# A change to a kernel

A Trainium2 kernel in Tile. Each change is traced through the code before it is run; then its result is given, and at the end why.

## The inputs

From the reference program:

~~~python
D_MODEL = 1024
BATCH = 1
SEQ = 1024
DEPTH = 1
N_ATTN_HEADS = 8
HEAD_DIM = 64
ATTN_WIDTH = N_ATTN_HEADS * HEAD_DIM
N_CONV_GROUPS = 8
CONV_GROUP_DIM = 64
CONV_WIDTH = N_CONV_GROUPS * CONV_GROUP_DIM
CONV_KSIZE = 3
D_FF = 2816
Q_BLOCK = 128
N_SUBLAYERS = 3
N_MOD = 3
EPS = 1e-6
FFN_RES_WEIGHT = 0.5
MIX_IN_WIDTH = 3 * CONV_WIDTH + 3 * ATTN_WIDTH + 2 * D_MODEL
kernel_name = "hybrid_shortconv_stickbreaking_macaron_block"
_drawn_inputs = setup_inputs
def setup_inputs(seed: int = 0) -> dict:
    key = jax.random.key(seed)
    ks = jax.random.split(key, 24)
    f32 = jnp.float32
    L, D = DEPTH, D_MODEL
    def nrm(k, shape, s):
        return jax.random.normal(k, shape, f32) * s
    return {
        "x": nrm(ks[0], (BATCH, SEQ, D), 1.0),
        "c": nrm(ks[1], (BATCH, D), 1.0),
        "w_ada": nrm(ks[2], (L, D, N_SUBLAYERS * N_MOD * D), 0.5 * D ** -0.5),
        "b_ada": nrm(ks[3], (L, N_SUBLAYERS * N_MOD * D), 0.02),
        "norm1_g": 1.0 + nrm(ks[4], (L, D), 0.02),
        "ffn1_w_gu": nrm(ks[5], (L, D, 2 * D_FF), D ** -0.5),
        "ffn1_w_down": nrm(ks[6], (L, D_FF, D), D_FF ** -0.5),
        "norm2_g": 1.0 + nrm(ks[7], (L, D), 0.02),
        "w_mix_in": nrm(ks[8], (L, D, MIX_IN_WIDTH), D ** -0.5),
        "b_merge": nrm(ks[9], (L, 2, D), 0.02),
        "conv_w": nrm(ks[10], (L, CONV_KSIZE, CONV_WIDTH), CONV_KSIZE ** -0.5),
        "w_conv_out": nrm(ks[11], (L, CONV_WIDTH, D), CONV_WIDTH ** -0.5),
        "w_attn_out": nrm(ks[12], (L, ATTN_WIDTH, D), ATTN_WIDTH ** -0.5),
        "w_out": nrm(ks[13], (L, D, D), D ** -0.5),
        "norm3_g": 1.0 + nrm(ks[14], (L, D), 0.02),
        "ffn2_w_gu": nrm(ks[15], (L, D, 2 * D_FF), D ** -0.5),
        "ffn2_w_down": nrm(ks[16], (L, D_FF, D), D_FF ** -0.5),
        "final_g": 1.0 + nrm(ks[17], (D,), 0.02),
    }
def setup_inputs(seed=0):
    import zlib
    import numpy as np
    out = dict(_drawn_inputs(seed))
    spreads = {}
    factors = {'norm1_g': 8.0,
     'norm2_g': 7.217,
     'b_merge': 8.0,
     'norm3_g': 64.0,
     'final_g': 8.093,
     'w_attn_out': 3.04}
    for name, (base, spread) in spreads.items():
        noise = np.random.default_rng([zlib.crc32(name.encode()), seed]).standard_normal(out[name].shape)
        drawn = base * np.exp(spread * noise) if base else spread * noise
        out[name] = __import__('jax').numpy.asarray(drawn.astype(out[name].dtype))
    for name, factor in factors.items():
        out[name] = (out[name] * factor).astype(out[name].dtype)
    return out
~~~

## The kernel

This version passes the check below.

~~~python
from contextlib import ExitStack
import concourse.bass as bass
import concourse.tile as tile
from concourse import mybir
from concourse._compat import with_exitstack
F32 = mybir.dt.float32
F32R = mybir.dt.float32r
AF = mybir.ActivationFunctionType
ALU = mybir.AluOpType
P = 128
T = 1024
D = 1024
KT = D // P
HALF = 512
FF = 2816
NF = FF // P
NH = 8
EPS = 1e-6
NEG = -1.0e30
C_BADA, C_N1, C_N2, C_N3, C_FG, C_BM, C_CW, C_END = 0, 72, 80, 88, 96, 104, 120, 132
BANKS = {"za": 2, "fb": 3, "dn": 2, "st": 1}
PAGES = {"R": 8, "U": 16, "H": 8, "WR": 3, "WS": 11}
GB_PLAN = (2, 0, 1, 0, 1, 0, 2, 2)
LNEXP = "natural_log_exp_and_others"
def hcols(h):
    return slice(h * HALF, (h + 1) * HALF)
@with_exitstack
def block_kernel(
    ctx: ExitStack,
    tc: tile.TileContext,
    xT: bass.AP,
    c_row: bass.AP,
    vecs: bass.AP,
    w_ada: bass.AP,
    w_gu1: bass.AP,
    w_dn1: bass.AP,
    w_mix: bass.AP,
    w_v: bass.AP,
    w_co: bass.AP,
    w_ao: bass.AP,
    w_o: bass.AP,
    w_gu2: bass.AP,
    w_dn2: bass.AP,
    outT: bass.AP,
    stages: int = 9,
):
    nc = tc.nc
    dma = nc.sync.dma_start
    act = nc.scalar.activation
    cp = ctx.enter_context(tc.tile_pool(name="cp", bufs=1))
    big = ctx.enter_context(tc.tile_pool(name="big", bufs=8))
    tp = ctx.enter_context(tc.tile_pool(name="tp", bufs=2))
    ps = ctx.enter_context(tc.tile_pool(name="ps", bufs=1, space=bass.MemoryType.PSUM))
    dram = ctx.enter_context(tc.tile_pool(name="dram", bufs=1, space=bass.MemoryType.DRAM))
    def page(tag, name, dt=F32):
        return big.tile([P, T], dt, tag=tag, bufs=PAGES[tag], name=name)
    def bank(tag, name):
        return ps.tile([P, HALF], F32, tag=tag, bufs=BANKS[tag], name=name)
    def tmp(tag, name, dt=F32):
        return tp.tile([P, HALF], dt, tag=tag, bufs=2, name=name)
    def split(raw, name, tag="WS", lo=nc.vector):
        wh = page(tag, f"{name}h", F32R)
        wl = page(tag, f"{name}l", F32R)
        nc.scalar.copy(out=wh, in_=raw)
        lo.tensor_tensor(out=wl, in0=raw, in1=wh.bitcast(F32), op=ALU.subtract)
        return wh, wl
    def load_split(src, name, tag="WS", lo=nc.vector):
        raw = page("WR", f"{name}r")
        dma(out=raw, in_=src)
        return split(raw, name, tag, lo)
    def put_split(hi, lo, c, src):
        nc.scalar.copy(out=hi[:, c], in_=src)
        nc.vector.tensor_sub(out=lo[:, c], in0=src, in1=hi[:, c].bitcast(F32))
    def prod(out, terms, first=True, last=True):
        n = len(terms)
        for i, (l, r) in enumerate(terms):
            nc.tensor.matmul(out, l, r, start=first and i == 0, stop=last and i == n - 1)
    def term(whl, idx, uhl, cols):
        hi, lo = whl
        uh, ul = uhl
        w = slice(idx * P, (idx + 1) * P)
        return [(hi[:, w], uh[:, cols]), (hi[:, w], ul[:, cols]), (lo[:, w], uh[:, cols])]
    def terms(whl, idx, uhls, cols):
        return [t for kt, uhl in enumerate(uhls) for t in term(whl, idx + kt, uhl, cols)]
    act_last = {}
    def act_table(name, after):
        with tc.issue_after(after):
            return nc.scalar.preload_act_table_set(name).ins
    R = []
    for kt in range(KT):
        r = page("R", f"x{kt}")
        dma(out=r, in_=xT[kt])
        R.append(r)
    cb = page("WS", "cb")
    dma(out=cb, in_=c_row.to_broadcast([P, D]))
    vec = cp.tile([P, C_END], F32, name="vec")
    dma(out=vec, in_=vecs)
    ident = cp.tile([P, P], F32, name="ident")
    nc.gpsimd.memset(ident, 1.0)
    nc.gpsimd.affine_select(out=ident, in_=ident, pattern=[[-1, P]], compare_op=ALU.is_equal,
                            fill=0.0, base=0, channel_multiplier=1)
    onesd = cp.tile([P, P], F32, name="onesd")
    nc.gpsimd.memset(onesd, 1.0 / D)
    epsb = cp.tile([P, 1], F32, name="epsb")
    nc.gpsimd.memset(epsb, EPS)
    act_last["silu"] = act(out=cb, in_=cb, func=AF.Silu).ins
    mods = [cp.tile([P, KT], F32, name=f"mod{m}") for m in range(9)]
    def ada_block(m, nb, tag, queue, on_pool):
        w = page(tag, f"wa{m}_{nb}")
        queue(out=w, in_=w_ada[m * KT + nb])
        acc = mods[m][:, nb:nb + 1]
        if on_pool:
            act_last["pool"] = nc.gpsimd.tensor_tensor(out=w, in0=w, in1=cb, op=ALU.mult).ins
            act(out=w, in_=w, func=AF.Identity, accum_out=acc)
        else:
            nc.vector.scalar_tensor_tensor(out=w, in0=w, scalar=1.0, in1=cb, op0=ALU.mult, op1=ALU.mult,
                                           accum_out=acc)
    def ada_bias(m, c=slice(0, KT)):
        nc.vector.tensor_add(out=mods[m][:, c], in0=mods[m][:, c],
                             in1=vec[:, C_BADA + 8 * m + c.start:C_BADA + 8 * m + c.stop])
    def scale_gain(a, m, gcol, c=slice(0, KT)):
        nc.vector.scalar_tensor_tensor(out=a[:, c], in0=mods[m][:, c], scalar=1.0,
                                       in1=vec[:, gcol + c.start:gcol + c.stop], op0=ALU.add, op1=ALU.mult)
    gain = [cp.tile([P, KT], F32, name=f"gain{s}") for s in range(3)]
    def ada(m):
        for nb in range(KT):
            ada_block(m, nb, "WS", nc.gpsimd.dma_start, nb % 2 == 1)
        ada_bias(m)
        if m % 3 == 1:
            scale_gain(gain[m // 3], m, (C_N1, C_N2, C_N3)[m // 3])
        if m in (2, 8):
            nc.vector.tensor_scalar_mul(out=mods[m], in0=mods[m], scalar1=0.5)
    def ssq(acc, kt, c, nm):
        if kt == 0:
            act(out=acc[:, c], in_=R[kt][:, c], func=AF.Square)
        else:
            s = tmp("sg", f"sq{nm}")
            act(out=s, in_=R[kt][:, c], func=AF.Square)
            nc.vector.tensor_add(out=acc[:, c], in0=acc[:, c], in1=s)
    def rstd(acc, h, nm):
        c = hcols(h)
        v = bank("st", f"nv{nm}")
        prod(v, [(onesd, acc[:, c])])
        y = tmp("ot", f"ny{nm}")
        a = tmp("ah", f"na{nm}")
        if "lnexp" not in act_last or act_last["lnexp"][0] is not act_last["silu"]:
            act_last["lnexp"] = (act_last["silu"], act_table(LNEXP, act_last["silu"]))
        with tc.issue_after(act_last["lnexp"][1]):
            act(out=a, in_=v, func=AF.Ln, bias=epsb, scale=1.0)
            act_last["rstd"] = act(out=y, in_=a, func=AF.Exp, scale=-0.5).ins
        nc.vector.scalar_tensor_tensor(out=a, in0=v, scalar=EPS, in1=y, op0=ALU.add, op1=ALU.mult)
        nc.vector.scalar_tensor_tensor(out=a, in0=a, scalar=-0.5, in1=y, op0=ALU.mult, op1=ALU.mult)
        nc.vector.scalar_tensor_tensor(out=y, in0=a, scalar=1.5, in1=y, op0=ALU.add, op1=ALU.mult)
        return y
    def new_u(nm):
        return [(page("U", f"uh{nm}{kt}", F32R), page("U", f"ul{nm}{kt}", F32R)) for kt in range(KT)]
    def modulate(u, y, h, kt, a, b, nm):
        c = hcols(h)
        t = tmp("hf", f"md{nm}{kt}{h}")
        nc.vector.scalar_tensor_tensor(out=t, in0=R[kt][:, c], scalar=a[:, kt:kt + 1], in1=y,
                                       op0=ALU.mult, op1=ALU.mult)
        hi, lo = u[kt]
        act(out=hi[:, c], in_=t, func=AF.Identity, bias=b[:, kt:kt + 1], scale=1.0)
        nc.vector.scalar_tensor_tensor(out=lo[:, c], in0=t, scalar=b[:, kt:kt + 1],
                                       in1=hi[:, c].bitcast(F32), op0=ALU.add, op1=ALU.subtract)
    class Ffn:
        def __init__(self, u, w_gu, w_dn, gate, nm, tag):
            self.tag = tag
            self.u, self.w_gu, self.w_dn, self.gate, self.nm = u, w_gu, w_dn, gate, nm
            self.hs, self.w = {}, {}
        def load(self, f):
            n = self.nm
            self.w[f] = (load_split(self.w_gu[f], f"{n}g{f}"), load_split(self.w_gu[NF + f], f"{n}u{f}"))
        def glu(self, f, h, bg, bu):
            n = self.nm
            if f not in self.hs:
                self.hs[f] = (page(self.tag, f"{n}hh{f}", F32R), page(self.tag, f"{n}hl{f}", F32R))
            s = tmp("sg", f"{n}sg{f}{h}")
            act_last["silu"] = act(out=s, in_=bg, func=AF.Silu).ins
            t = tmp("hf", f"{n}hf{f}{h}")
            nc.vector.tensor_mul(out=t, in0=s, in1=bu)
            put_split(*self.hs[f], hcols(h), t)
        def gu(self, f, h):
            n = self.nm
            bg = bank("za", f"{n}bg{f}{h}")
            bu = bank("fb", f"{n}bu{f}{h}")
            prod(bg, terms(self.w[f][0], 0, self.u, hcols(h)))
            prod(bu, terms(self.w[f][1], 0, self.u, hcols(h)))
            self.glu(f, h, bg, bu)
        def load_down(self, fs):
            self.wd = [load_split(self.w_dn[f], f"{self.nm}d{f}") for f in fs]
        def down(self, fs, h, tail=None):
            c = hcols(h)
            for dt in range(KT):
                b = bank("dn", f"{self.nm}dn{fs[0]}{dt}{h}")
                prod(b, [t for w, f in zip(self.wd, fs) for t in term(w, dt, self.hs[f], c)])
                nc.vector.scalar_tensor_tensor(out=R[dt][:, c], in0=b, scalar=self.gate[:, dt:dt + 1],
                                               in1=R[dt][:, c], op0=ALU.mult, op1=ALU.add)
                if tail:
                    tail(dt, h)
        def down_wide(self, fs, h, tail):
            c = hcols(h)
            tags = ["dn", "dn", "fb", "fb", "fb", "za", "za"]
            bs = [bank(t, f"{self.nm}dw{dt}") for dt, t in enumerate(tags)]
            for dt, b in enumerate(bs):
                prod(b, term(self.wd[0], dt, self.hs[fs[0]], c), last=False)
            for dt in range(KT):
                t = term(self.wd[1], dt, self.hs[fs[1]], c)
                if dt < len(bs):
                    b = bs[dt]
                    prod(b, t, first=False)
                else:
                    b = bank("dn", f"{self.nm}dw{dt}")
                    prod(b, term(self.wd[0], dt, self.hs[fs[0]], c) + t)
                nc.vector.scalar_tensor_tensor(out=R[dt][:, c], in0=b, scalar=self.gate[:, dt:dt + 1],
                                               in1=R[dt][:, c], op0=ALU.mult, op1=ALU.add)
                tail(dt, h)
        def run(self, start, hooks, done):
            for f in range(start, NF - 1):
                self.load(f)
                for h in range(2):
                    self.gu(f, h)
                for m in hooks.get(f, ()):
                    ada(m)
                if f >= 2 and f % 2 == 0:
                    self.load_down((f - 2, f - 1))
                    for h in range(2):
                        self.down((f - 2, f - 1), h)
            f = NF - 1
            self.load(f)
            acc = page("WS", f"{self.nm}acc")
            def tail(dt, h):
                ssq(acc, dt, hcols(h), f"{self.nm}{dt}{h}")
            for h in range(2):
                self.gu(f, h)
                if h == 0:
                    self.load_down((f - 1, f))
                    self.down((f - 1, f), h, tail)
                else:
                    self.down_wide((f - 1, f), h, tail)
                done(acc, h)
    acc = page("WS", "acc_a")
    for kt in range(KT):
        if kt == 0:
            act(out=acc, in_=R[kt], func=AF.Square)
        else:
            s = page("WS", f"sqa{kt}")
            act(out=s, in_=R[kt], func=AF.Square)
            nc.vector.tensor_add(out=acc, in0=acc, in1=s)
    ys = [rstd(acc, h, f"a{h}") for h in range(2)]
    u1 = new_u("a")
    f1 = Ffn(u1, w_gu1, w_dn1, mods[2], "f", "H")
    b0 = {("g", 0, h): bank("za", f"sg0{h}") for h in range(2)}
    b0.update({("u", 0, h): bank("fb", f"su0{h}") for h in range(2)})
    b0.update({("g", 1, 0): bank("fb", "sg10"), ("g", 1, 1): bank("dn", "sg11")})
    sw = {}
    for kt in range(KT):
        one = slice(kt, kt + 1)
        ada_block(0, kt, "H", dma, True)
        ada_block(1, kt, "H", dma, False)
        if kt < 4:
            k = (("g", 0), ("u", 0), ("g", 1), ("u", 1))[kt]
            sw[k] = load_split(w_gu1[k[1] + (NF if k[0] == "u" else 0)], f"s{k[0]}{k[1]}", lo=nc.gpsimd)
        ada_bias(0, one)
        ada_bias(1, one)
        scale_gain(gain[0], 1, C_N1, one)
        for h in range(2):
            modulate(u1, ys[h], h, kt, gain[0], mods[0], "a")
    for kt in range(KT):
        for (w, f, h), b in b0.items():
            prod(b, term(sw[w, f], kt, u1[kt], hcols(h)), kt == 0, kt == KT - 1)
    for h in range(2):
        f1.glu(0, h, b0["g", 0, h], b0["u", 0, h])
    for h in range(2):
        bu = bank("dn", f"su1{h}")
        prod(bu, terms(sw["u", 1], 0, u1, hcols(h)))
        f1.glu(1, h, b0["g", 1, h], bu)
    with tc.issue_after(act_last["pool"]):
        ada(2)
    def final(acc, h):
        y = rstd(acc, h, f"fin{h}")
        c = hcols(h)
        for kt in range(KT):
            if kt % 2 == 0:
                fo = page("WS", f"fo{kt}{h}")
            t = fo[:, hcols(kt % 2)]
            nc.vector.scalar_tensor_tensor(out=t, in0=R[kt][:, c], scalar=vec[:, C_FG + kt:C_FG + kt + 1],
                                           in1=y, op0=ALU.mult, op1=ALU.mult)
            dma(out=outT[kt, :, c], in_=t)
    u2 = []
    def norm2(acc, h):
        y = rstd(acc, h, f"b{h}")
        if h == 0:
            u2.extend(new_u("b"))
        for kt in range(KT):
            modulate(u2, y, h, kt, gain[1], mods[3], "b")
    f1.run(2, {4: (3,), 6: (4,), 8: (5,), 10: (6,), 12: (7,), 14: (8,)}, final if stages == 1 else norm2)
    if stages == 1:
        return
    res_d = dram.tile([KT, P, T], F32, name="res_d")
    m1_d = dram.tile([KT, P, T], F32, name="m1_d")
    gb_d = dram.tile([KT, P, T], F32, name="gb_d")
    o_d = dram.tile([4, P, T], F32, name="o_d")
    store = nc.gpsimd.dma_start
    for kt in range(KT):
        store(out=res_d[kt], in_=R[kt])
    wv = [load_split(w_v[i], f"wv{i}") for i in range(4)]
    V = []
    for q in range(2):
        js = range(4 * q, 4 * q + 4)
        bs = [bank("za" if j % 4 < 2 else "fb", f"bv{j}") for j in js]
        for kt in range(KT):
            wh, wl = wv[kt // 2]
            wc = hcols(kt % 2)
            uh, ul = u2[kt]
            for j, b in zip(js, bs):
                c = slice(j * P, (j + 1) * P)
                prod(b, [(uh[:, c], wh[:, wc]), (uh[:, c], wl[:, wc]), (ul[:, c], wh[:, wc])],
                     kt == 0, kt == KT - 1)
        for j, b in zip(js, bs):
            v = page("H", f"V{j}", F32R)
            vv = v.rearrange("p (h s d) -> p h s d", h=NH, s=2)
            bb = b.rearrange("p (h d) -> p h d", h=NH)
            nc.scalar.copy(out=vv[:, :, 0, :], in_=bb)
            nc.vector.tensor_sub(out=vv[:, :, 1, :], in0=bb, in1=vv[:, :, 0, :].bitcast(F32))
            V.append(v)
    cv = []
    for ft in range(4):
        wx = load_split(w_mix[8 + ft], f"wx{ft}")
        wc_ = load_split(w_mix[4 + ft], f"wc{ft}")
        wb = load_split(w_mix[ft], f"wb{ft}")
        ch = page("R", f"cvh{ft}", F32R)
        cl = page("R", f"cvl{ft}", F32R)
        vt = page("WS", f"cvv{ft}")
        for h in range(2):
            c = hcols(h)
            o = h * HALF
            bx = bank("za", f"bx{ft}{h}")
            prod(bx, terms(wx, 0, u2, c))
            xs = tmp("sg", f"xs{ft}{h}")
            nc.scalar.copy(out=xs, in_=bx)
            bc = bank("fb", f"bc{ft}{h}")
            prod(bc, terms(wc_, 0, u2, c))
            nc.vector.tensor_mul(out=vt[:, c], in0=xs, in1=bc)
            bb = bank("za", f"bb{ft}{h}")
            prod(bb, terms(wb, 0, u2, c))
            y = tmp("hf", f"cy{ft}{h}")
            for d in range(3):
                w = vec[:, C_CW + 4 * (2 - d) + ft:C_CW + 4 * (2 - d) + ft + 1]
                if d == 0:
                    nc.vector.tensor_scalar_mul(out=y, in0=vt[:, c], scalar1=w)
                else:
                    s = d if h == 0 else 0
                    nc.vector.scalar_tensor_tensor(out=y[:, s:], in0=vt[:, o + s - d:o + HALF - d], scalar=w,
                                                   in1=y[:, s:], op0=ALU.mult, op1=ALU.add)
            nc.vector.tensor_mul(out=y, in0=y, in1=bb)
            put_split(ch, cl, c, y)
        cv.append((ch, cl))
    wco = None
    for n in range(KT):
        wg = load_split(w_mix[24 + n], f"wga{n}")
        if n % 2 == 0:
            wco = load_split(w_co[n // 2], f"wco{n}")
        for h in range(2):
            c = hcols(h)
            b = bank("za", f"bga{n}{h}")
            prod(b, terms(wg, 0, u2, c))
            s = tmp("sg", f"sga{n}{h}")
            act_last["ga"] = act(out=s, in_=b, func=AF.Sigmoid, bias=vec[:, C_BM + n:C_BM + n + 1],
                                 scale=1.0).ins
            b2 = bank("dn", f"bya{n}{h}")
            prod(b2, terms(wco, 4 * (n % 2), cv, c))
            m = tmp("hf", f"m1{n}{h}")
            nc.vector.tensor_mul(out=m, in0=s, in1=b2)
            store(out=m1_d[n, :, c], in_=m)
    lnexp = act_table(LNEXP, act_last["ga"])
    qk = {}
    def qk_fill(p):
        wq = load_split(w_mix[12 + p], f"wq{p}")
        yield
        qr, kr = qk[p] = (page("R", f"qr{p}"), page("R", f"kr{p}"))
        wk = None
        for h in range(2):
            b = bank("fb", f"bq{p}{h}")
            prod(b, terms(wq, 0, u2, hcols(h)))
            nc.scalar.mul(out=qr[:, hcols(h)], in_=b, mul=0.125)
            if h == 0:
                wk = load_split(w_mix[16 + p], f"wk{p}")
            yield
        for h in range(2):
            b = bank("fb", f"bk{p}{h}")
            prod(b, terms(wk, 0, u2, hcols(h)))
            nc.scalar.copy(out=kr[:, hcols(h)], in_=b)
            yield
    def gb_fill(n):
        wg = load_split(w_mix[32 + n], f"wgb{n}")
        yield
        for h in range(2):
            b = bank("fb", f"bgb{n}{h}")
            prod(b, terms(wg, 0, u2, hcols(h)))
            g = tmp("ot", f"gb{n}{h}")
            act(out=g, in_=b, func=AF.Identity, bias=vec[:, C_BM + 8 + n:C_BM + 9 + n], scale=1.0)
            store(out=gb_d[n, :, hcols(h)], in_=g)
            yield
    ops = {}
    def head_ops(hd):
        qr, kr = qk[hd // 2]
        s = slice((hd % 2) * 64, (hd % 2) * 64 + 64)
        q = slice(64 - s.start, 128 - s.start)
        Q, KA, KB = ops[hd] = tuple(page("R", f"{n}{hd}", F32R) for n in ("Q", "KA", "KB"))
        nc.vector.tensor_copy(out=Q[s], in_=qr[s])
        nc.vector.tensor_sub(out=Q[q], in0=qr[s], in1=Q[s].bitcast(F32))
        yield
        nc.vector.tensor_copy(out=KA[s], in_=kr[s])
        nc.vector.tensor_copy(out=KA[q], in_=kr[s])
        yield
        nc.gpsimd.tensor_tensor(out=KB[s], in0=kr[s], in1=KA[s].bitcast(F32), op=ALU.subtract)
        yield
        nc.vector.tensor_sub(out=KB[q], in0=kr[s], in1=KA[s].bitcast(F32))
        yield
    A = {}
    def row(hd, i):
        Q, KA, KB = ops[hd]
        W = P * (i + 1)
        if i < 4:
            if i % 2 == 0:
                A[hd, "p"] = page("WS", f"a{hd}_{i}")
            a0 = A[hd, "p"][:, hcols(i % 2)]
        else:
            a0 = page("WS", f"a{hd}_{i}")
        A[hd, i] = a0
        prev = None
        for n, (k0, k1) in enumerate([(0, W)] if i < 4 else [(HALF, W), (0, HALF)]):
            w = k1 - k0
            nm = f"{hd}_{i}_{n}"
            b = bank("za", f"z{nm}")[:, :w]
            lq = Q[:, i * P:(i + 1) * P]
            prod(b, [(lq, KA[:, k0:k1]), (lq, KB[:, k0:k1])])
            z = a0[:, k0:k1]
            nc.scalar.copy(out=z, in_=b)
            if n == 0:
                nc.gpsimd.affine_select(out=z[:, w - P:], in_=z[:, w - P:], pattern=[[-1, P]],
                                        compare_op=ALU.is_gt, fill=NEG, base=0, channel_multiplier=1)
            l = tmp(("sg", "hf")[n], f"l{nm}")[:, :w]
            act(out=l, in_=z, func=AF.Abs)
            act(out=l, in_=l, func=AF.Exp, scale=-1.0)
            act(out=l, in_=l, func=AF.Ln, bias=1.0, scale=1.0)
            nc.vector.scalar_tensor_tensor(out=l, in0=z, scalar=0.0, in1=l, op0=ALU.max, op1=ALU.add)
            nc.vector.tensor_tensor_scan(
                out=l[:, ::-1], data0=l[:, ::-1], data1=l[:, ::-1],
                initial=0.0 if prev is None else prev[:, 0:1], op0=ALU.add, op1=ALU.bypass)
            nc.gpsimd.tensor_tensor(out=z, in0=z, in1=l, op=ALU.subtract)
            act_last["exp"] = act(out=z, in_=z, func=AF.Exp).ins
            prev = l
    ob = {}
    oh = {}
    def av(hd, hf, j):
        nj = 4 * hf + 4
        if j == 0:
            ob[0] = bank("st", f"o{hd}{hf}")
        o = ob[0]
        i0 = max(4 * hf, j)
        c = slice((i0 - 4 * hf) * P, HALF)
        w = HALF - c.start
        tb = bank("dn", f"t{hd}{hf}{j}")
        for i in range(i0, 4 * hf + 4):
            nc.tensor.transpose(tb[:, (i - 4 * hf) * P:(i - 4 * hf + 1) * P],
                                A[hd, i][:, j * P:(j + 1) * P], ident)
        ah = tmp("ah", f"ah{hd}{hf}{j}", F32R)
        al = tmp("al", f"al{hd}{hf}{j}", F32R)
        nc.vector.tensor_copy(out=ah[:, :w], in_=tb[:, c])
        nc.vector.tensor_sub(out=al[:, :w], in0=tb[:, c], in1=ah[:, :w].bitcast(F32))
        v = V[j][:, hd * P:(hd + 1) * P]
        nc.tensor.matmul(o[:, c], v, ah[:, :w], start=(j == 0), stop=False)
        nc.tensor.matmul(o[:, c], v, al[:, :w], start=False, stop=(j == nj - 1))
        if j == nj - 1:
            s = slice((hd % 2) * 64, (hd % 2) * 64 + 64)
            ot = tmp("ot", f"ot{hd}{hf}")
            nc.scalar.copy(out=ot[s], in_=o[64:128])
            nc.vector.tensor_add(out=ot[s], in0=ot[s], in1=o[0:64])
            if hd < 6:
                store(out=o_d[hd // 2, s, hcols(hf)], in_=ot[s])
            else:
                if 3 not in oh:
                    oh[3] = (page("R", "oh3", F32R), page("R", "ol3", F32R))
                wh, wl = oh[3]
                co = hcols(hf)
                nc.scalar.copy(out=wh[s, co], in_=ot[s])
                nc.vector.tensor_sub(out=wl[s, co], in0=ot[s], in1=wh[s, co].bitcast(F32))
    def chain(*gens):
        for g in gens:
            yield from g
    def step(g):
        return next(g, None)
    for _ in qk_fill(0):
        pass
    for _ in head_ops(0):
        pass
    gbs = iter(range(KT))
    fill = iter(())
    last = None
    with tc.issue_after(lnexp):
        for hd in range(NH):
            even = hd % 2 == 0
            todo = []
            if not even and hd < 7:
                todo.append(qk_fill(hd // 2 + 1))
            for _ in range(GB_PLAN[hd]):
                todo.append(gb_fill(next(gbs)))
            fill = chain(fill, *todo)
            for hf in range(2):
                nxt = iter(())
                if even and hf == 0 or hd == 7:
                    pass
                if hf == 1 and hd < 7:
                    nxt = head_ops(hd + 1)
                for r in range(4):
                    if hf == 1:
                        step(nxt)
                    row(hd, 4 * hf + r)
                    if last:
                        lh, lf = last
                        for j in range(r * (lf + 1), (r + 1) * (lf + 1)):
                            av(lh, lf, j)
                    step(fill)
                last = (hd, hf)
        for j in range(8):
            av(7, 1, j)
        for _ in fill:
            pass
    for p in range(3):
        raw = page("WR", f"or{p}")
        dma(out=raw, in_=o_d[p])
        oh[p] = split(raw, f"o{p}", "R")
    oh = [oh[p] for p in range(4)]
    for kt in range(KT):
        R[kt] = page("H", f"res{kt}")
        dma(out=R[kt], in_=res_d[kt])
    mg = new_u("m")
    wao = None
    for n in range(KT):
        if n % 2 == 0:
            wao = load_split(w_ao[n // 2], f"wao{n}")
        for h in range(2):
            c = hcols(h)
            g = tmp("sg", f"g2{n}{h}")
            dma(out=g, in_=gb_d[n, :, c])
            m = tmp("hf", f"m2{n}{h}")
            dma(out=m, in_=m1_d[n, :, c])
            with tc.issue_after(act_last["exp"]):
                act_last["silu"] = act(out=g, in_=g, func=AF.Sigmoid).ins
            b = bank("fb", f"byb{n}{h}")
            prod(b, terms(wao, 4 * (n % 2), oh, c))
            nc.vector.tensor_mul(out=g, in0=g, in1=b)
            nc.vector.tensor_add(out=m, in0=m, in1=g)
            put_split(*mg[n], c, m)
    acc3 = page("WS", "acc3")
    def out_half(n, h, wo):
        c = hcols(h)
        b = bank("fb", f"bo{n}{h}")
        prod(b, terms(wo, 0, mg, c))
        nc.vector.scalar_tensor_tensor(out=R[n][:, c], in0=b, scalar=mods[5][:, n:n + 1], in1=R[n][:, c],
                                       op0=ALU.mult, op1=ALU.add)
        ssq(acc3, n, c, f"c{n}{h}")
    u3 = []
    def norm3(acc, h):
        y = rstd(acc, h, f"c{h}")
        if h == 0:
            u3.extend(new_u("c"))
        for kt in range(KT):
            modulate(u3, y, h, kt, gain[2], mods[6], "c")
    done = final if stages == 2 else norm3
    for n in range(KT - 3):
        wo = load_split(w_o[n], f"wo{n}")
        for h in range(2):
            out_half(n, h, wo)
    wos = [load_split(w_o[n], f"wo{n}") for n in range(KT - 3, KT)]
    for h in range(2):
        for i in range(3):
            out_half(KT - 3 + i, h, wos[i])
        done(acc3, h)
    if stages == 2:
        return
    Ffn(u3, w_gu2, w_dn2, mods[8], "s", "R").run(0, {}, final)
def layout(inputs):
    import numpy as np
    g = {k: np.asarray(v) for k, v in inputs.items()}
    def cols(v):
        return np.ascontiguousarray(v.reshape(-1, P).T)
    def tiles(w):
        k, n = w.shape
        return np.ascontiguousarray(w.reshape(k // P, P, n // P, P).transpose(2, 1, 0, 3)).reshape(n // P, P, k)
    def half_tiles(w):
        return np.ascontiguousarray(
            w.reshape(4, P, 4, 2, P).transpose(2, 1, 3, 0, 4)).reshape(4, P, 1024)
    vecs = np.concatenate([cols(g["b_ada"][0]), cols(g["norm1_g"][0]), cols(g["norm2_g"][0]),
                           cols(g["norm3_g"][0]), cols(g["final_g"]), cols(g["b_merge"][0]),
                           cols(g["conv_w"][0])], axis=1)
    wm = g["w_mix_in"][0]
    return [
        ("xT", np.ascontiguousarray(g["x"][0].T).reshape(KT, P, T)),
        ("c_row", g["c"]),
        ("vecs", np.ascontiguousarray(vecs)),
        ("w_ada", np.ascontiguousarray(g["w_ada"][0].T).reshape(9 * KT, P, D)),
        ("w_gu1", tiles(g["ffn1_w_gu"][0])),
        ("w_dn1", np.ascontiguousarray(g["ffn1_w_down"][0]).reshape(NF, P, D)),
        ("w_mix", tiles(wm)),
        ("w_v", np.ascontiguousarray(
            wm[:, 2560:3072].reshape(4, 2, P, 512).transpose(0, 2, 1, 3)).reshape(4, P, 1024)),
        ("w_co", half_tiles(g["w_conv_out"][0])),
        ("w_ao", half_tiles(g["w_attn_out"][0])),
        ("w_o", tiles(g["w_out"][0])),
        ("w_gu2", tiles(g["ffn2_w_gu"][0])),
        ("w_dn2", np.ascontiguousarray(g["ffn2_w_down"][0]).reshape(NF, P, D)),
    ]
def kernel(**inputs):
    import numpy as _np
    import concourse.bacc as _bacc
    import concourse.tile as _tile
    from concourse import mybir as _mybir
    from concourse.bass_utils import run_bass_kernel_spmd as _run
    nc = _bacc.Bacc("TRN2", target_bir_lowering=False, num_devices=1)
    arrays, args = {}, []
    for name, a in layout(inputs):
        arrays[f"in_{name}_dram"] = a
        args.append(nc.dram_tensor(f"in_{name}_dram", a.shape, _mybir.dt.from_np(a.dtype), kind="ExternalInput").ap())
    args.append(nc.dram_tensor("out_0_dram", (KT, P, T), F32, kind="ExternalOutput").ap())
    with _tile.TileContext(nc) as tc:
        block_kernel(tc, *args)
    r = _run(nc, [arrays], core_ids=[0])
    got = _np.asarray(r.results[0]["out_0_dram"]).reshape(D, T)
    return _np.ascontiguousarray(got.T).reshape(1, T, D)
~~~

## The check

Each version is built for the chip and then run in the instruction-level simulator with its race detector on. The run must end, and the outputs must be finite and agree with the reference within bounds. A version can fail by a data race, a semaphore race, a deadlock, NaN or inf, wrong values, a read of memory that it has not written, or a refusal by the build. The simulator fills memory that was never written with NaN and refuses most reads of bytes that still belong to an earlier tile. Tile gives a tile its slot at its first write; tiles of one tag take their slots in the order in which the code first writes them, while other ready work may be reordered; a deadlock over slots is found when the kernel is built.

## Change 1, to the kernel above

~~~diff
--- before.py
+++ after.py
@@ -18,9 +18,10 @@
 EPS = 1e-6
 NEG = -1.0e30
 C_BADA, C_N1, C_N2, C_N3, C_FG, C_BM, C_CW, C_END = 0, 72, 80, 88, 96, 104, 120, 132
-BANKS = {"za": 2, "fb": 3, "dn": 2, "st": 1}
+BANKS = {"za": 3, "fb": 2, "dn": 2, "st": 1}
 PAGES = {"R": 8, "U": 16, "H": 8, "WR": 3, "WS": 11}
 GB_PLAN = (2, 0, 1, 0, 1, 0, 2, 2)
+GROUPS = (((0, 3), (1, 2)), ((4,), (5,), (6,), (7,)))
 LNEXP = "natural_log_exp_and_others"
 def hcols(h):
     return slice(h * HALF, (h + 1) * HALF)
@@ -301,11 +302,11 @@
     m1_d = dram.tile([KT, P, T], F32, name="m1_d")
     gb_d = dram.tile([KT, P, T], F32, name="gb_d")
     o_d = dram.tile([4, P, T], F32, name="o_d")
+    v_d = dram.tile([8, P, T], F32, name="v_d")
     store = nc.gpsimd.dma_start
     for kt in range(KT):
         store(out=res_d[kt], in_=R[kt])
     wv = [load_split(w_v[i], f"wv{i}") for i in range(4)]
-    V = []
     for q in range(2):
         js = range(4 * q, 4 * q + 4)
         bs = [bank("za" if j % 4 < 2 else "fb", f"bv{j}") for j in js]
@@ -323,7 +324,7 @@
             bb = b.rearrange("p (h d) -> p h d", h=NH)
             nc.scalar.copy(out=vv[:, :, 0, :], in_=bb)
             nc.vector.tensor_sub(out=vv[:, :, 1, :], in0=bb, in1=vv[:, :, 0, :].bitcast(F32))
-            V.append(v)
+            store(out=v_d[j], in_=v.bitcast(F32))
     cv = []
     for ft in range(4):
         wx = load_split(w_mix[8 + ft], f"wx{ft}")
@@ -418,40 +419,41 @@
         yield
         nc.vector.tensor_sub(out=KB[q], in0=kr[s], in1=KA[s].bitcast(F32))
         yield
+    V = {}
+    def load_v(hd):
+        V[hd] = page("H", f"V_{hd}", F32R)
+        dma(out=V[hd].bitcast(F32).rearrange("p (j c) -> p j c", j=8),
+            in_=v_d[:, :, hd * P:(hd + 1) * P].rearrange("j p c -> p j c"))
     A = {}
-    def row(hd, i):
+    def rows(hd, idx):
         Q, KA, KB = ops[hd]
-        W = P * (i + 1)
-        if i < 4:
-            if i % 2 == 0:
-                A[hd, "p"] = page("WS", f"a{hd}_{i}")
-            a0 = A[hd, "p"][:, hcols(i % 2)]
-        else:
-            a0 = page("WS", f"a{hd}_{i}")
-        A[hd, i] = a0
-        prev = None
-        for n, (k0, k1) in enumerate([(0, W)] if i < 4 else [(HALF, W), (0, HALF)]):
-            w = k1 - k0
-            nm = f"{hd}_{i}_{n}"
-            b = bank("za", f"z{nm}")[:, :w]
-            lq = Q[:, i * P:(i + 1) * P]
-            prod(b, [(lq, KA[:, k0:k1]), (lq, KB[:, k0:k1])])
-            z = a0[:, k0:k1]
-            nc.scalar.copy(out=z, in_=b)
-            if n == 0:
-                nc.gpsimd.affine_select(out=z[:, w - P:], in_=z[:, w - P:], pattern=[[-1, P]],
-                                        compare_op=ALU.is_gt, fill=NEG, base=0, channel_multiplier=1)
-            l = tmp(("sg", "hf")[n], f"l{nm}")[:, :w]
-            act(out=l, in_=z, func=AF.Abs)
-            act(out=l, in_=l, func=AF.Exp, scale=-1.0)
-            act(out=l, in_=l, func=AF.Ln, bias=1.0, scale=1.0)
-            nc.vector.scalar_tensor_tensor(out=l, in0=z, scalar=0.0, in1=l, op0=ALU.max, op1=ALU.add)
-            nc.vector.tensor_tensor_scan(
-                out=l[:, ::-1], data0=l[:, ::-1], data1=l[:, ::-1],
-                initial=0.0 if prev is None else prev[:, 0:1], op0=ALU.add, op1=ALU.bypass)
-            nc.gpsimd.tensor_tensor(out=z, in0=z, in1=l, op=ALU.subtract)
-            act_last["exp"] = act(out=z, in_=z, func=AF.Exp).ins
-            prev = l
+        a = page("WS" if idx[0] < 4 else "H", f"a{hd}_{idx[0]}")
+        tot = 0
+        for i in idx:
+            W = P * (i + 1)
+            A[hd, i] = (a, tot)
+            for k0 in range(0, W, HALF):
+                w = min(HALF, W - k0)
+                b = bank("za", f"z{hd}_{i}_{k0}")[:, :w]
+                lq = Q[:, i * P:(i + 1) * P]
+                prod(b, [(lq, KA[:, k0:k0 + w]), (lq, KB[:, k0:k0 + w])])
+                nc.scalar.copy(out=a[:, tot + k0:tot + k0 + w], in_=b)
+            tot += W
+            z = a[:, tot - P:tot]
+            nc.gpsimd.affine_select(out=z, in_=z, pattern=[[-1, P]], compare_op=ALU.is_gt,
+                                    fill=NEG, base=0, channel_multiplier=1)
+        a = a[:, :tot]
+        l = page("WS", f"l{hd}_{idx[0]}")[:, :tot]
+        act(out=l, in_=a, func=AF.Abs)
+        act(out=l, in_=l, func=AF.Exp, scale=-1.0)
+        act(out=l, in_=l, func=AF.Ln, bias=1.0, scale=1.0)
+        nc.vector.scalar_tensor_tensor(out=l, in0=a, scalar=0.0, in1=l, op0=ALU.max, op1=ALU.add)
+        for i in idx:
+            o = A[hd, i][1]
+            c = l[:, o:o + P * (i + 1)][:, ::-1]
+            nc.vector.tensor_tensor_scan(out=c, data0=c, data1=c, initial=0.0, op0=ALU.add, op1=ALU.bypass)
+        nc.gpsimd.tensor_tensor(out=a, in0=a, in1=l, op=ALU.subtract)
+        act_last["exp"] = act(out=a, in_=a, func=AF.Exp).ins
     ob = {}
     oh = {}
     def av(hd, hf, j):
@@ -464,13 +466,14 @@
         w = HALF - c.start
         tb = bank("dn", f"t{hd}{hf}{j}")
         for i in range(i0, 4 * hf + 4):
+            a, off = A[hd, i]
             nc.tensor.transpose(tb[:, (i - 4 * hf) * P:(i - 4 * hf + 1) * P],
-                                A[hd, i][:, j * P:(j + 1) * P], ident)
+                                a[:, off + j * P:off + (j + 1) * P], ident)
         ah = tmp("ah", f"ah{hd}{hf}{j}", F32R)
         al = tmp("al", f"al{hd}{hf}{j}", F32R)
         nc.vector.tensor_copy(out=ah[:, :w], in_=tb[:, c])
         nc.vector.tensor_sub(out=al[:, :w], in0=tb[:, c], in1=ah[:, :w].bitcast(F32))
-        v = V[j][:, hd * P:(hd + 1) * P]
+        v = V[hd][:, j * P:(j + 1) * P]
         nc.tensor.matmul(o[:, c], v, ah[:, :w], start=(j == 0), stop=False)
         nc.tensor.matmul(o[:, c], v, al[:, :w], start=False, stop=(j == nj - 1))
         if j == nj - 1:
@@ -492,6 +495,7 @@
             yield from g
     def step(g):
         return next(g, None)
+    load_v(0)
     for _ in qk_fill(0):
         pass
     for _ in head_ops(0):
@@ -510,17 +514,17 @@
             fill = chain(fill, *todo)
             for hf in range(2):
                 nxt = iter(())
-                if even and hf == 0 or hd == 7:
-                    pass
                 if hf == 1 and hd < 7:
                     nxt = head_ops(hd + 1)
-                for r in range(4):
+                    load_v(hd + 1)
+                for r, idx in enumerate(GROUPS[hf]):
                     if hf == 1:
                         step(nxt)
-                    row(hd, 4 * hf + r)
+                    rows(hd, idx)
                     if last:
                         lh, lf = last
-                        for j in range(r * (lf + 1), (r + 1) * (lf + 1)):
+                        nj = (4, 1)[hf]
+                        for j in range(r * nj, (r + 1) * nj):
                             av(lh, lf, j)
                     step(fill)
                 last = (hd, hf)
~~~

### Trace

**Step 1. Hunks in diff order.**
- `BANKS`: za 2→3, fb 3→2, for all users of those PSUM tags; new `GROUPS`.
- `v_d`, a DRAM tile [8,128,1024]; the list `V` goes.
- V pages (tag H) are stored to `v_d[j]` instead of kept.
- `load_v(hd)`: a page of tag H, filled by one DMA from `v_d`.
- `row` becomes `rows`: the query blocks of one group share one page (WS or H), and `l` is now a WS page. `A[hd,i]` becomes (page, offset).
- `av`: operand slices use the offset and `V[hd]`.
- `load_v(0)` before the head loop, and `load_v(hd + 1)` in the hf == 1 branch.
- Row loop: two or four trips instead of four and four; `nj = (4, 1)[hf]`. `step(fill)` and `step(nxt)` stay inside that loop.

**Step 2. Banks.** 3+2+2+1 = 8, the whole PSUM. But `b0` opens three fb tiles: su00, su01, sg10. Does the third, with two slots, lock the build? sg10's first matmul waits for su00's slot. su00 is freed once its eight kt terms are done and `f1.glu(0, 0, ...)` has read it. Those terms read `u1` and `sw` and write another bank, so none depends on sg10. They come later in the code, but other ready work may be reordered past the blocked first write. The third fb tile in `down_wide` is alike: dw2's second product reads `wd[1]` and `hs[fs[1]]`, and its `scalar_tensor_tensor` frees the bank, none of it behind dw4. Neither place holds a forced cycle under the slot rule as given.

**Step 3. v_d.** `store(out=v_d[j], ...)` writes all 8×128×1024 elements for j = 0..7. `load_v` reads `v_d[:, :, hd*128:(hd+1)*128]` as p, j, c into [128, 8, 128], matching the page. Head hd's columns in `vv` are `h s d` = 2·64 per head, so the slice holds hi then lo of that head. `V[hd][:, j*P:(j+1)*P]` is therefore the old `V[j][:, hd*P:(hd+1)*P]`. The store issues on GpSimd and the load on SP. The Trainium skill's DMA page says issuing order does not order DMAs; a completion wait must. `v_d` is a pool tile, so Tile tracks the write and the read and generates that wait. This closes.

**Step 4. rows and av indices.** idx (0,3): tot 0→128→640; A[hd,0] offset 0, A[hd,3] offset 128. idx (1,2): 256, then 640. idx (7,): k0 = 0 and 512, tot 1024. Each page suffices, and each bank slice has w ≤ 512. The mask falls on each block's last 128 columns, which is the diagonal. The scan runs per block, reversed, with initial 0.0, now over up to 1024 columns in one instruction, so no carry is needed. GpSimd's `affine_select` and subtract touch only SBUF. In `av`, block j of query i is at off + j·128, with j ≤ i, all written. At hf=0 `last` is (hd−1,1): r=0 does j 0..3 and r=1 does 4..7. At hf=1, `last` is (hd,0): one j per trip over four trips. Complete.

**Step 5. H and WS slots.** H over the first heads: V_0, V_1, a0_4..a0_7, V_2, a1_4 make eight. a1_5 takes a slot freed by `av(0,1,*)`, which ran at hd=1, hf=0. WS: two `a` pages, an `l` or two, and up to four weight pages, about eight of 11. No cycle shows.

**Step 6. The fill generators.** The number of `step(fill)` calls per head fell from 8 to 2+4 = 6. Does a generator still finish what `head_ops` reads? `qk_fill` pauses five times: after the wq load; after q half 0 (and the wk load); after q half 1; after k half 0; after k half 1.

Head 0: `GB_PLAN[0]` = 2 puts in two `gb_fill`s, 2×3 = 6 pauses, and six steps use them up. `head_ops(1)` reads `qk[0]`, which the loop before the heads ran to its end. Fine.

Head 1: `todo.append(qk_fill(1))`, GB_PLAN[1] = 0.
- hf=0, r=0: the old generator ends and `load_split(w_mix[13])` runs; pause.
- hf=0, r=1: `qk[1]` is made, bq half 0 goes to `qr[:, 0:512]`, wk loads; pause.
- hf=1: `nxt = head_ops(2)`. r=0 calls `step(nxt)` first: `qr, kr = qk[1]`, then `nc.vector.tensor_copy(out=Q[s], in_=qr[s])`.

`qr[s]` spans all 1024 columns. Columns 512..1023 are written by the third resumption, `nc.scalar.mul(out=qr[:, hcols(1)], ...)`, which is called only at the end of that same r=0 trip.

**Step 7. Can reordering save it?** Dependencies follow the order of the code. The copy comes before the half-1 write, so the later write is ordered after the read, not before. The read meets bytes that qr1 has not written. In the earlier code hf=0 gave four steps, so q half 1 was written by then; the smaller loop removed two.

**Step 8. The next trip.** hf=1, r=1: `step(nxt)` runs `tensor_copy(out=KA[s], in_=kr[s])` after three fill steps (load, q0, q1). `kr` has no write at all yet; k half 0 comes at the end of r=1 and k half 1 at the end of r=2. KA is thus taken from a page with no earlier writer. Its slot would come at its first write, which the code puts after the read; whether the builder refuses this or lets the simulator see it, the printed lines do not show. At r=2, `KB[s]` reads `kr[s]` with half 1 still missing.

**Step 9. Later heads.** Heads 3 and 5 queue `qk_fill(2)` and `qk_fill(3)` the same way. Head 2 has one `gb_fill`, 3 pauses plus head 1's leftovers, so head 3 opens with `qk_fill(2)` and again has only two steps before `head_ops(4)`. The fault repeats.

**Step 10. Weighing.** Layout, banks and slots close, though step 2 leans on reordering. The certain fault is in program order: `head_ops(2)` reads the second half of `qr1`, then all of `kr1`, before anything writes them. The forecast is a read of unwritten memory, with a build-time stop over `kr`'s slot as the less likely face of it.

Verdict before the run: it reads memory that it has not written, or goes out of bounds (chance of passing: 4 in 100).

### Result

The version read memory that it had not written, or went out of bounds.

~~~text
RuntimeError: Attempt to read data for sbuf tensor qr1_7345 (id: 751) accessed memory that's potentially conflicting with
  - qr0_6777 (line 57, id: 684)
~~~

## Trying a fix

Steps 6 and 7 found this: `qr1_7345` is the page of `qk_fill(1)`, whose columns 512..1023 are unwritten when `head_ops(2)` copies `qr[s]`, so its bytes still belong to `qr0_6777`. Steps 8 and 9 add `kr1` and heads 3 and 5. Two missing resumptions per `hf == 0` must be restored.

~~~diff
--- before.py
+++ after.py
@@ -528,4 +528,6 @@
                             av(lh, lf, j)
                     step(fill)
+                    if hf == 0:
+                        step(fill)
                 last = (hd, hf)
         for j in range(8):
~~~

Four resumptions in `hf == 0` write both halves of `qr` and half of `kr`; the fifth, in trip r=0 of `hf == 1`, completes `kr` before r=1 reads it. Heads 3 and 5 match. In code order about 7 of 11 WS pages are live and R stays within 8. The two-slot `fb` tag and the reload through `v_d` could hide a second fault, but each traces clean, so passing is likely. Chance of passing: 87 in 100.

The patched version passed the check.

The pass confirms that two resumptions per trip at hf=0 suffice and that the two-slot `fb` tag and the `v_d` reload hold in this check; the patched version was not run on a chip.

The patch cures the fault and gives up only the even spread of fill work. "Two missing resumptions per `hf == 0` must be restored" is too wide: only heads 1, 3 and 5 need them, so by the same count a guard on odd heads would serve (not run).

## Why change 1 failed

The rule is the check's refusal to read an earlier tile's bytes. Tile tracks dependencies in traced order, so a write traced after the read waits for it and cannot feed it.

Before the change, four trips at hf=0 protected these lines: q was complete before `head_ops` began, and k before `KA` was read.

A chip would be harmed too (not run): the copy takes stale bytes.

The trace in hindsight. The forecast was right. Step 6 decided it, by counting two fill steps before `head_ops(2)` against the third resumption that writes q half 1.

Step 9 is false in one detail: "3 pauses plus head 1's leftovers". There are none, since head 1's sixth step ends `qk_fill(1)`, whose five pauses are used up. Its conclusion of two steps for head 3 stands.

Step 2 rested on reordering; the patched version keeps `"fb": 2` and passes, so the two-slot doubt is settled. Step 8's unwritten `kr` is a second instance of the fault, cured by the same patch.

To carry over. When a change shortens a loop that also advances a generator of pending work, recount the resumptions made before each consumer and compare them with the resumption that writes the last bytes the consumer reads.
